# A change to a kernel

A Trainium2 kernel in raw Bass. Each change is traced through the code before it is run; then its result is given, and at the end why.

## The inputs

From the reference program:

~~~python
D_MODEL = 1024
BATCH = 1
SEQ = 256
DEPTH = 1
HEAD_DIM = 64
N_HEADS_MOBA = 8
N_HEADS_SB = 8
D_MOBA = N_HEADS_MOBA * HEAD_DIM
D_SB = N_HEADS_SB * HEAD_DIM
MOBA_BLOCK = 256
MOBA_TOP_K = 3
Q_CHUNK = 128
ROPE_THETA = 500000.0
ROPE_DIM = HEAD_DIM // 4
D_FF = 2816
FFN_RES = 0.5
EPS = 1e-6
D_IN = 3 * D_MOBA + 3 * D_SB + 2 * D_MODEL
NEG = -1e30
DEPTH_2 = 2
CHUNK = 64
N_MEM = 256
A_GROUPS = 4
A_GROUP_DIM = 128
A_WIDTH = A_GROUPS * A_GROUP_DIM
A_BLOCK = 128
FOX_HEADS = 8
FOX_HEAD_DIM = 64
FOX_WIDTH = FOX_HEADS * FOX_HEAD_DIM
Q_BLOCK = 128
POOL_WINDOWS = (2, 4, 8, 16)
POOL_GROUP_DIM = 128
POOL_WIDTH = len(POOL_WINDOWS) * POOL_GROUP_DIM
CONV_WIDTH = 512
CONV_K = 3
MIX_WIDTH = 1024
EVEN_IN = 2 * A_WIDTH + 3 * FOX_WIDTH + FOX_HEADS
ODD_IN = POOL_WIDTH + 3 * CONV_WIDTH
XA_HEADS = 4
XA_HEAD_DIM = 128
XA_WIDTH = XA_HEADS * XA_HEAD_DIM
D_FF_2 = -(-(8 * D_MODEL) // (3 * 256)) * 256
N_EVEN = (DEPTH_2 + 1) // 2
N_ODD = DEPTH_2 // 2
def setup_inputs(seed=0):
    out = dict(first_inputs(seed))
    for name, value in second_inputs(seed + 1).items():
        if name != "x":
            out[name + "_2"] = value
    return out
def setup_inputs(seed=0):
    import zlib
    import numpy as np
    out = dict(_drawn_inputs(seed))
    spreads = {}
    factors = {'b_gate': 8.0,
     'g_xa_2': 8.0,
     'g_mem_2': 5.558,
     'xa_gq_2': 8.0,
     'xa_gk_2': 8.0,
     'e_g_qn_2': 5.912,
     'e_g_kn_2': 5.207,
     'o_s_pool_2': 2.95}
    for name, (base, spread) in spreads.items():
        noise = np.random.default_rng([zlib.crc32(name.encode()), seed]).standard_normal(out[name].shape)
        drawn = base * np.exp(spread * noise) if base else spread * noise
        out[name] = __import__('jax').numpy.asarray(drawn.astype(out[name].dtype))
    for name, factor in factors.items():
        out[name] = (out[name] * factor).astype(out[name].dtype)
    return out
~~~

## The kernel

This version passes the check below. Parts that the changes do not touch are left out, as marked.

~~~python
from contextlib import ExitStack
import numpy as np
import concourse.bass as bass
from concourse import mybir
from concourse.alu_op_type import AluOpType as ALU
F32 = mybir.dt.float32
F32R = mybir.dt.float32r
I32 = mybir.dt.int32
U16 = mybir.dt.uint16
ACT = mybir.ActivationFunctionType
AX = mybir.AxisListType
P = 128
T = 256
NT = T // P
D = 1024
KT = D // P
FF = 2816
FC = 256
NFC = FF // FC
NEG = -1e30
EPS = 1e-6
ROPE_HALF = 8
POOL_WINDOWS = (2, 4, 8, 16)
UNIT = 1024
# ... lines 25 to 30 stand in the diff
          ("xq0", 4), ("xo0", 4), ("ffn2", 66), ("o_in", 16), ("o_out", 8), ("xq1", 4), ("xo1", 4), ("ffn3", 66)]
FIRST = {}
TOTAL = 0
for _name, _count in STREAM:
    FIRST[_name] = TOTAL
    TOTAL += _count
NFFN = 2 * NRAW
# ... lines 38 to 66 left out
def shape_constants():
    idx = np.arange(P)
    ident = np.eye(P, dtype=np.float32)
# ... lines 70 to 95 left out
def two_block_kernel(nc, d, out):
    ctx = ExitStack()
    with ctx:
        def sb(name, shape, dt=F32):
            return ctx.enter_context(nc.sbuf_tensor("sb_" + name, shape, dt))
        def sem(name):
            return ctx.enter_context(nc.semaphore(name))
        raw = sb("raw", [P, NRAW, UNIT])
        wh = sb("wh", [P, NSPLIT, UNIT], F32R)
        wl = sb("wl", [P, NSPLIT, UNIT], F32R)
        x = sb("x", [P, NT, D])
        aTh = sb("aTh", [P, KT, T], F32R)
        aTl = sb("aTl", [P, KT, T], F32R)
# ... lines 109 to 123 left out
        ident = sb("ident", [P, P])
        tri = sb("tri", [P, P])
        ones = sb("ones", [P, 384])
# ... lines 127 to 135 left out
        ssq = sb("ssq", [P, 24])
# ... lines 137 to 159 left out
        gf = gates[:, :, :].rearrange("p t c -> p (t c)")
        final_gain = zf[:, 0:D]
        gvB = z[:, 1, 5, :]
        raws = [raw[:, i, :] for i in range(NRAW)]
        for t, m in ((0, 2), (0, 4), (1, 2)):
            raws.append(z[:, t, m:m + 2, :].rearrange("p m c -> p (m c)"))
        mem_x = gf[:, 0:NT * D].rearrange("p (t c) -> p t c", t=NT)
        kTm = [gf[:, D * l:D * l + D].rearrange("p (h t) -> p h t", h=4) for l in range(2)]
        memT = gf[:, NT * D:].rearrange("p (k t) -> p k t", k=KT)
# ... lines 169 to 175 stand in the diff
        planesT = probs[:, 3, :].bitcast(U16)
        hT = probsT[:, 0, :].rearrange("p (k t) -> p k t", k=2)
        hT_halves = probsT[:, 0, :].bitcast(U16).rearrange("p (k t r h) -> p h k t r", k=2, t=NT, h=2)
        soft = shared[:, 0:768].rearrange("p (s c) -> p s c", s=2)
# ... lines 180 to 191 left out
        bank = [ctx.enter_context(nc.psum_tensor(f"bank{i}", [P, 512], F32)) for i in range(8)]
        def kview(ap):
            return ap.rearrange("(k p) n -> p k n", p=P)
        ffn_w = [tuple(kview(d[n][l]) for n in names) for names, l in (
# ... lines 196 to 201 left out
        FFN_FIRST_BANK = [2, 4, 2, 2]
# ... lines 203 to 206 left out
        MEM1_FILL = 4
        AFTER_OUT = (2, 4, 5, 7, 8)
        loaded = [sem(f"loaded{i}") for i in range(NFFN)]
# ... lines 210 to 223 stand in the diff
        x_pre = sem("x_pre")
        xt_psum = sem("xt_psum")
        a_high = sem("a_high")
        a_low = sem("a_low")
        ssq_done = sem("ssq_done")
# ... lines 229 to 255 left out
        ident_in = sem("ident_in")
# ... lines 257 to 344 left out
        xv = d["x"][0].rearrange("(t p) c -> p t c", p=P)
        block = ctx.enter_context(nc.Block())
        @block.sync
        def _(sp):
# ... lines 349 to 352 left out
            def free_raw(u, c=0):
                if not isinstance(c, int):
                    sp.wait_ge(low_done, u - NFFN + 1 + 6 * c)
                    return
                u += 6 * c
                if BEFORE[u] is not None:
                    sp.wait_ge(low_done, BEFORE[u] + 1)
                if u in Z_FREE:
                    sp.wait_ge(units_used, Z_FREE[u])
            def load_square(u, w, k0, n0):
                free_raw(u)
                for j in range(2):
                    sp.dma_start(raws[SLOT[u]][:, 512 * j:512 * j + 512],
                                 w[:, k0 + j, n0:n0 + 512]).then_inc(loaded[SLOT[u]], 16)
# ... lines 367 to 369 left out
            def load_quarters(u, w):
                for i, (kq, h) in enumerate(QUARTERS):
                    free_raw(u + i)
                    for j in range(2):
                        dst = raws[SLOT[u + i]][:, 512 * j:512 * j + 512].rearrange("p (k n) -> p k n", k=2)
                        k0 = 4 * kq + 2 * j
                        sp.dma_start(dst, w[:, k0:k0 + 2, 256 * h:256 * h + 256]).then_inc(loaded[SLOT[u + i]], 16)
            def load_gate_up(u, f, i, chunk, c=0):
                free_raw(u, c)
                dst = raws[SLOT[u]].rearrange("p (k g n) -> p g k n", k=2, g=2)
                for g in range(2):
                    sp.dma_start(dst[:, g], ffn_w[f][g][:, 2 * i:2 * i + 2, bass.ds(FC * chunk, FC)])\
                      .then_inc(loaded[SLOT[u]], 16)
            def load_down(u, f, k, c=0):
                free_raw(u, c)
                for j in range(2):
                    sp.dma_start(raws[SLOT[u]][:, 512 * j:512 * j + 512],
                                 ffn_w[f][2][:, bass.ds(k, 1), 512 * j:512 * j + 512])\
# ... lines 388 to 422 stand in the diff
            for m, n0 in enumerate(W_IN_COLS):
                load_chunk(FIRST["w_in"] + 4 * m, w_in, n0)
            for n in range(2):
# ... lines 426 to 437 left out
            for m, n0 in enumerate(E_IN_COLS):
                load_chunk(FIRST["e_in"] + 4 * m, e_in, n0)
# ... lines 440 to 457 left out
            for n in range(2):
                for t in range(NT):
                    sp.wait_ge(x_ready, 32 + 2 * n + t + 1)
                    sp.dma_start(ov[:, t, 512 * n:512 * n + 512], x[:, t, 512 * n:512 * n + 512])\
                      .then_inc(stored, 16)
            sp.wait_ge(stored, 64)
        @block.gpsimd
        def _(pool):
            links = [0]
            def link(ins):
                links[0] += 1
                ins.then_inc(pool_chain, 1)
                pool.wait_ge(pool_chain, links[0])
            pool.memset(zeros[:].bitcast(F32), 0.0).then_inc(const_set, 1)
            pool.memset(half_neg[:], -0.5).then_inc(const_set, 1)
            pool.memset(wf_hl_flat[:, 16 * KT:].bitcast(F32), 0.0).then_inc(const_set, 1)
            pool.memset(ones[:], 1.0).then_inc(const_set, 1)
            pool.wait_ge(const_set, 4)
            def token_rstd(stat, n):
                pool.wait_ge(ssq_done, 2 * (n + 1))
                c = slice(2 * stat, 2 * stat + 2)
                link(pool.tensor_scalar(msq[:, c], ssq[:, c], 1.0 / D, EPS, ALU.mult, ALU.add))
                pool.tensor_tensor(rstd[:, c], msq[:, c], half_neg[:, 0:2], ALU.pow).then_inc(rstd_ready, 1)
            def head_rstd(n, slot, count, width, scaled=False):
                pool.wait_ge(hssq_done, n + 1)
                a, b = (1.0, width * EPS) if scaled else (1.0 / width, EPS)
# ... lines 484 to 494 stand in the diff
                           allow_slow_non_contiguous=True).then_inc(pos_in, 16)
            fr = d["c_inv_freq"]
            pool.dma_start(invf[:], bass.AP(fr.tensor, fr.offset, [[0, P], [1, ROPE_HALF]])).then_inc(pos_in, 16)
# ... lines 498 to 500 left out
            link(pool.tensor_copy(pos_f[:], pos_i[:]))
            for t in range(NT):
                ins = pool.tensor_scalar(ang[:, t, :], invf[:], pos_f[:, t:t + 1], None, ALU.mult)
            link(ins)
            MAGIC = 1.5 * 2.0 ** 23
            for _ in range(2):
                link(pool.tensor_scalar(turn[:], ang[:], float(1.0 / (2.0 * np.pi)), MAGIC, ALU.mult, ALU.add))
                link(pool.tensor_scalar(turn[:], turn[:], MAGIC, None, ALU.subtract))
                link(pool.tensor_copy(turn_h[:], turn[:]))
                link(pool.tensor_tensor(turn_l[:], turn[:], turn_h[:].bitcast(F32), ALU.subtract))
# ... lines 511 to 517 left out
            for i in range(4):
                pool.wait_ge(units_used, 30 + 6 * i)
                pool.dma_start(gates[:, 0, 512 * i:512 * i + 512], bass.AP(bg.tensor, bg.offset + 512 * i, [[0, P], [1, 512]]))\
                    .then_inc(bias_in, 16)
            pool.wait_ge(units_used, 54)
            pool.dma_start(tri[:], d["c_tri"]).then_inc(consts_in, 16)
            pool.dma_start(causal[:], d["c_causal"]).then_inc(consts_in, 16)
            pool.wait_ge(units_used, 60)
# ... lines 526 to 528 left out
            pool.tensor_scalar(turn_p[:], turn_p[:], -1.0, float(np.pi / 2), ALU.mult, ALU.add).then_inc(cos_arg, 1)
# ... lines 530 to 537 left out
            for i in range(4):
                pool.wait_ge(units_used, FIRST["ffn1"] + 9 + 6 * i)
                pool.dma_start(memT[:, 2 * i:2 * i + 2, :], d["h_memT"][:, 2 * i:2 * i + 2, :]).then_inc(memt_in, 16)
                pool.wait_ge(units_used, FIRST["ffn1"] + 12 + 6 * i)
                pool.dma_start(mem_x[:, :, 256 * i:256 * i + 256], mv[:, :, 256 * i:256 * i + 256]).then_inc(mem_in, 16)
            for i in range(2):
                pool.wait_ge(units_used, FIRST["ffn1"] + 36 + 6 * i)
                pool.dma_start(final_gain[:, 512 * i:512 * i + 512], bass.AP(fn.tensor, fn.offset + 512 * i, [[0, P], [1, 512]]))\
                    .then_inc(fin_in, 16)
            pool.wait_ge(units_used, FIRST["ffn1"] + 48)
# ... lines 548 to 571 left out
        def _(act):
            links = [0]
            def link(ins):
                links[0] += 1
                ins.then_inc(act_chain, 1)
                act.wait_ge(act_chain, links[0])
            def copy(dst, src, scale=1.0):
                return act.activation(dst, src, ACT.Copy, scale=scale)
            def split(u, c=0):
                u = u + LEAD
                if isinstance(c, int):
                    u, c = u + 6 * c, 0
                    if u >= TOTAL:
                        return
                act.wait_ge(loaded[SLOT[u]], 32 * NTH[u] + 32 * c)
                if u >= NSPLIT:
                    act.wait_ge(units_used, u - NSPLIT + 1 + 6 * c)
                copy(wh[:, u % NSPLIT, :], raws[SLOT[u]]).then_inc(high_done, 1)
            def splits(u, n):
                for i in range(n):
                    split(u + i)
            def xt_high_pair(norm, g):
                col = NORM_FILL[norm][1]
                act.wait_ge(xt_psum, 4 * (norm - 1) + g + 1)
                for j in range(2):
                    copy(aTh[:, 2 * g + j, :], bank[6 + g % 2][:, T * j:T * j + T],
                         vecs[:, col + 2 * g + j:col + 2 * g + j + 1]).then_inc(a_high, 1)
# ... lines 599 to 605 stand in the diff
            def token_ssq(stat, src):
                for t in range(NT):
                    junk_free()
                    squares[0] += 1
                    act.activation(junk[:], src[:, t, :], ACT.Square,
                                   accum_out=ssq[:, 2 * stat + t:2 * stat + t + 1]).then_inc(ssq_done, 1)
# ... lines 612 to 617 left out
            def ffn(f, tail=None):
# ... lines 619 to 623 left out
                def ht_step(n, dst):
                    act.wait_ge(ht_psum, 2 * f + n)
                    copy(dst, bank[6][:, :]).then_inc(ht_high, 1)
# ... lines 627 to 631 left out
                def turned_step(c):
                    act.wait_ge(hT_joined, (NFC - 2) * f + c)
                    copy(hTh[:, :, :], hT).then_inc(ht_high, 1)
                def turn_hidden():
                    act.dma_start_transpose(planesT.rearrange("p (b r) -> p b r", r=P), planes).then_inc(planes_turned, 16)
                def body(c, turned, tail_chunk=False):
# ... lines 638 to 642 left out
                    act.wait_ge(units_used, u + 8 + 6 * c)
# ... lines 644 to 655 left out
                        splits(u - 2, 2)
                    xt_high(norm, 1)
                split(u)
                if f > 0:
# ... lines 660 to 669 stand in the diff
                    body(c, True)
                body(NFC - 2, True, True)
                ht_step(2, aTh[:, 6:8, :])
# ... lines 673 to 704 stand in the diff
            xt_high(1, 1)
            split(u0)
            token_ssq(1, x)
# ... lines 708 to 714 left out
            def qt_evac(at, k, scale):
                act.wait_ge(at.qt_psum, 2 * k + 1)
                copy(qkT[:, k, 0:2, :], bank[QT_BANKS[k]][:, :], scale).then_inc(at.qt_evac_a, 1)
            def mix_high(m):
                act.wait_ge(units_used, u0 + 4 * m + 4)
                copy(z[:, 0, m, :], bank[W_IN_BANKS[m]][:, :], rs(1, 0)).then_inc(mix_evac_a, 1)
# ... lines 721 to 743 left out
            def pt_step(at, i, width, src=bank[6]):
# ... lines 745 to 747 left out
                copy(probsT[:, i % 2, 0:width], src[:, 0:width]).then_inc(at.pt_evac, 1)
            def y_step(at, i, kt0):
# ... lines 750 to 753 left out
                copy(yTh[:, kt0 + j, :], bank[7][:, T * (j % 2):T * (j % 2) + T]).then_inc(at.y_high, 1)
# ... lines 755 to 800 left out
            def merged_high(half):
                for g in (2 * half, 2 * half + 1):
                    act.wait_ge(mgt_psum, g + 1)
                    copy(yTh[:, 2 * g:2 * g + 2, :], bank[MERGED_BANKS[g]][:, :]).then_inc(mgt_high, 1)
# ... lines 805 to 808 left out
            def memory_high():
                act.wait_ge(memt_in, 64)
                for k in range(KT):
                    col = COL["g_mem_2"] + k
                    copy(yTh[:, k, :], memT[:, k, :], vecs[:, col:col + 1]).then_inc(m0_high, 1)
# ... lines 814 to 819 left out
            def evac(n_units, bank_, stat, dst, done, func=ACT.Copy, tiles=(0,)):
                act.wait_ge(units_used, n_units)
# ... lines 822 to 825 left out
            def head_squares(src, done, dst=junk[:]):
# ... lines 827 to 832 left out
                act.activation(dst.rearrange("p (t c) -> p t c", t=NT), src, ACT.Square).then_inc(sq_done, 1)
# ... lines 834 to 841 left out
            copy(wf_hl[:, :, 0:8], wf[:, :, :]).then_inc(wf_high, 1)
# ... lines 843 to 886 left out
            def memory_high_1(i):
                act.wait_ge(units_used, u0 + 17 + i)
                for k in (2 * i, 2 * i + 1):
                    col = COL["g_mem_2"] + KT + k
                    copy(aTh[:, k, :], memT[:, k, :], vecs[:, col:col + 1]).then_inc(a_high, 1)
# ... lines 892 to 897 left out
            for g in range(2):
                act.wait_ge(ya_psum, g + 1)
                copy(yTh[:, 2 * g:2 * g + 2, :], bank[6 + g][:, :]).then_inc(ya_high, 1)
# ... lines 901 to 911 left out
            def cross(l):
# ... lines 913 to 919 left out
                for h in range(2):
                    act.wait_ge(units_used, u + 3 + h)
                    c = slice(256 * h, 256 * h + 256)
                    copy(z[:, 0, 0, c], bank[4 - 4 * h][:, 0:256], rs(norm, 0)).then_inc(even_evac_a, 1)
# ... lines 924 to 927 left out
                for i in range(7):
# ... lines 929 to 940 left out
                    if 3 <= i:
                        act.wait_ge(at.pv_psum, 4 * l + i - 2)
                        copy(yTh[:, i - 3, :], bank[XA_Y_BANKS[(i - 3) % 2]][:, 0:T]).then_inc(at.y_high, 1)
# ... lines 944 to 956 left out
            copy(poolT[:, 0:2, :], bank[4][:, :]).then_inc(pool_evac[0], 1)
# ... lines 958 to 967 left out
            copy(xgT[:, 0:2, 2:258], bank[4][:, :]).then_inc(xgt_evac[0], 1)
# ... lines 969 to 971 left out
            for g in range(2):
                act.wait_ge(yd_ready, g + 1)
                copy(yTh[:, 4 + 2 * g:6 + 2 * g, :], convT[:, 2 * g:2 * g + 2, :]).then_inc(yd_high, 1)
# ... lines 975 to 978 left out
        def _(dve):
            links = [0]
            def link(ins):
                links[0] += 1
                ins.then_inc(dve_chain, 1)
                dve.wait_ge(dve_chain, links[0])
            def rs(stat, t):
                return rstd[:, 2 * stat + t:2 * stat + t + 1]
            def split(u, c=0):
                u = u + LEAD
                if isinstance(c, int):
                    u, c = u + 6 * c, 0
                    if u >= TOTAL:
                        return
                dve.wait_ge(high_done, u + 1 + 6 * c)
                dve.tensor_tensor(wl[:, u % NSPLIT, :], raws[SLOT[u]],
                                  wh[:, u % NSPLIT, :].bitcast(F32), ALU.subtract).then_inc(low_done, 1)
            def splits(u, n):
                for i in range(n):
                    split(u + i)
            def xt_low_pair(norm, g):
                fill, col = NORM_FILL[norm]
                dve.wait_ge(a_high, 8 * fill + 2 * g + 2)
                for j in range(2):
                    k = 2 * g + j
                    dve.scalar_tensor_tensor(aTl[:, k, :], bank[6 + g % 2][:, T * j:T * j + T],
                                             vecs[:, col + k:col + k + 1], aTh[:, k, :].bitcast(F32),
                                             ALU.mult, ALU.subtract).then_inc(a_low, 1)
# ... lines 1007 to 1037 left out
            def ffn(f, done, norm_after, tail=None):
# ... lines 1039 to 1044 left out
                def ht_step(c, low, high):
                    dve.wait_ge(ht_high, NFC * f + c + 1)
                    dve.tensor_tensor(low, bank[6][:, :], high.bitcast(F32), ALU.subtract).then_inc(ht_low, 1)
# ... lines 1048 to 1053 left out
                def turned_step(c):
                    dve.wait_ge(ht_high, NFC * f + c + 1)
                    dve.tensor_tensor(hTl[:, :, :], hT, hTh[:, :, :].bitcast(F32), ALU.subtract).then_inc(ht_low, 1)
                def body(c, turned):
# ... lines 1058 to 1062 left out
                    for i in range(2, 4):
                        split(u + 4 + i, c)
                    mul_step(c + 1)
                    for i in range(2):
# ... lines 1067 to 1075 stand in the diff
                    body(c, True)
                body(NFC - 2, True)
                ht_step(NFC - 1, aTl[:, 6:8, :], aTh[:, 6:8, :])
                if tail is not None:
                    tail()
                split(u + 64)
                hand_over(ffn_alpha[f], [2, 4], [(acc_done, 3 * f + 1), (acc_done, 3 * f + 2), (acc_done, 3 * f + 3),
                                                 (units_used, u + 66)], done, norm_after, [u + 65])
            def first_xt_low(k):
# ... lines 1085 to 1107 stand in the diff
                link(dve.tensor_scalar(vecs[0:64, col:col + 1], vecs[0:64, col:col + 1], 0.125, None, ALU.mult))
                dve.wait_ge(x_in, 32)
            ffn(0, x_ready, 1, before_hand_over)
            u0 = FIRST["w_in"]
            dve.wait_ge(rstd_ready, RSTD_ORDER[1] + 1)
            dve.wait_ge(consts_in, 48)
            def evac(n_units, bank_, stat, dst, done):
                dve.wait_ge(units_used, n_units)
# ... lines 1116 to 1142 left out
            def scores_step(at, heads, i):
# ... lines 1144 to 1146 left out
                if i >= 2:
                    before = heads[i - 2][0]
# ... lines 1149 to 1161 left out
            def weights_step(at, heads, i):
                kind, _ = heads[i]
                n_sb = sum(k == "sb" for k, _ in heads)
                if kind == "sb":
# ... lines 1166 to 1172 left out
                    dve.tensor_tensor(s, s, csum[:, :], ALU.subtract).then_inc(at.arg_done, 1)
# ... lines 1174 to 1179 left out
            def y_step(at, i, kt0):
# ... lines 1181 to 1184 left out
                dve.tensor_tensor(yTl[:, kt0 + j, :], bank[7][:, T * (j % 2):T * (j % 2) + T],
                                  yTh[:, kt0 + j, :].bitcast(F32), ALU.subtract).then_inc(at.y_low, 1)
# ... lines 1187 to 1194 left out
            def gate_b_step(n):
                c = slice(D + 512 * n, D + 512 * n + 512)
                dve.wait_ge(units_used, FIRST["branch_sb"] + 2 * n + 2)
# ... lines 1198 to 1210 left out
            def gate_step(m):
                c = slice(512 * (m - 6), 512 * (m - 6) + 512)
                dve.wait_ge(units_used, u0 + 4 * m + 4)
                for t in reversed(range(NT)):
                    dve.scalar_tensor_tensor(gates[:, t, c], bank[W_IN_BANKS[m] + t][:, :], rs(1, t), gates[:, 0, c],
                                             ALU.mult, ALU.add).then_inc(gate_evac, 1)
# ... lines 1217 to 1245 left out
            def merge(n):
                a, b = slice(512 * n, 512 * n + 512), slice(D + 512 * n, D + 512 * n + 512)
                dve.wait_ge(units_used, FIRST["branch_moba"] + 2 + 2 * n)
                for t in range(NT):
                    link(dve.tensor_tensor(gates[:, t, a], gates[:, t, a], bank[4 - 4 * n + t][:, :], ALU.mult))
                    dve.tensor_tensor(gates[:, t, a], gates[:, t, a], gates[:, t, b], ALU.add).then_inc(mg_ready, 1)
            def merged_low(half):
                for g in (2 * half, 2 * half + 1):
                    dve.wait_ge(mgt_high, g + 1)
                    dve.tensor_tensor(yTl[:, 2 * g:2 * g + 2, :], bank[MERGED_BANKS[g]][:, :],
                                      yTh[:, 2 * g:2 * g + 2, :].bitcast(F32), ALU.subtract).then_inc(mgt_low, 1)
# ... lines 1257 to 1265 left out
            def memory_low():
                for k in range(KT):
                    dve.wait_ge(m0_high, k + 1)
                    col = COL["g_mem_2"] + k
                    dve.scalar_tensor_tensor(yTl[:, k, :], memT[:, k, :], vecs[:, col:col + 1],
                                             yTh[:, k, :].bitcast(F32), ALU.mult, ALU.subtract).then_inc(m0_low, 1)
# ... lines 1272 to 1283 left out
            def head_sums(n, slot, heads, src=junk[:]):
                dve.wait_ge(sq_done, n + 1)
                dve.tensor_reduce(hssq[:, slot, 0:NT * heads], src.rearrange("p (h c) -> p h c", h=NT * heads),
                                  AX.X, ALU.add).then_inc(hssq_done, 1)
# ... lines 1288 to 1303 left out
            dve.tensor_tensor(wf_hl[:, :, 8:16], wf[:, :, :], wf_hl[:, :, 0:8].bitcast(F32), ALU.subtract).then_inc(wf_low, 1)
# ... lines 1305 to 1332 left out
            dve.scalar_tensor_tensor(logf[:, :, :], logf[:, :, :], 0.0, logt[:, :, :], ALU.min, ALU.subtract).then_inc(f_ready, 1)
# ... lines 1334 to 1362 left out
            def memory_low_1(i):
                for k in (2 * i, 2 * i + 1):
                    col = COL["g_mem_2"] + KT + k
                    dve.wait_ge(a_high, 8 * MEM1_FILL + k + 1)
                    dve.scalar_tensor_tensor(aTl[:, k, :], memT[:, k, :], vecs[:, col:col + 1],
                                             aTh[:, k, :].bitcast(F32), ALU.mult, ALU.subtract).then_inc(a_low, 1)
# ... lines 1369 to 1385 left out
            for g in range(2):
                dve.wait_ge(ya_high, g + 1)
                dve.tensor_tensor(yTl[:, 2 * g:2 * g + 2, :], bank[6 + g][:, :], yTh[:, 2 * g:2 * g + 2, :].bitcast(F32),
                                  ALU.subtract).then_inc(ya_low, 1)
# ... lines 1390 to 1405 left out
            def cross(l):
# ... lines 1407 to 1409 left out
                def q_pair(h):
                    dve.wait_ge(units_used, u + 3 + h)
# ... lines 1412 to 1418 left out
                for i in range(7):
# ... lines 1420 to 1439 left out
                    for j in {4: (0, 1), 5: (2,), 6: (3,)}.get(i, ()):
                        dve.wait_ge(at.y_high, 4 * l + j + 1)
                        dve.tensor_tensor(yTl[:, j, :], bank[XA_Y_BANKS[j % 2]][:, 0:T], yTh[:, j, :].bitcast(F32),
                                          ALU.subtract).then_inc(at.y_low, 1)
# ... lines 1444 to 1457 left out
            for g in range(4):
                dve.wait_ge(yc_high, 2 * (g // 2) + 2)
                dve.scalar_tensor_tensor(yTl[:, g, :], bank[6 + g // 2][:, T * (g % 2):T * (g % 2) + T],
                                         vecs[:, COL["o_s_pool_2"] + g:COL["o_s_pool_2"] + g + 1],
                                         yTh[:, g, :].bitcast(F32), ALU.mult, ALU.subtract).then_inc(yc_low, 1)
# ... lines 1463 to 1488 left out
            for g in range(2):
                dve.wait_ge(yd_high, g + 1)
                dve.tensor_tensor(yTl[:, 4 + 2 * g:6 + 2 * g, :], convT[:, 2 * g:2 * g + 2, :],
                                  yTh[:, 4 + 2 * g:6 + 2 * g, :].bitcast(F32), ALU.subtract).then_inc(yd_low, 1)
# ... lines 1493 to 1497 left out
        def _(pe):
            def tok(t):
                return slice(P * t, P * t + P)
# ... lines 1501 to 1504 left out
            def square(u, k0, lh, ll, banks, start, stop, c=0, halfway=None):
                pe.wait_ge(low_done, u + 1 + 6 * c)
                order = [(j, t) for j in range(2) for t in range(NT)]
                for j, t in order:
                    if (j, t) == (1, 0) and halfway is not None:
                        halfway()
                    w = slice(512 * j, 512 * j + 512)
# ... lines 1512 to 1530 stand in the diff
                    if before is not None and i in before:
                        before[i]()
                    second = None
                    if ready is not None:
                        sem_, n = ready
                        if i == 0:
                            pe.wait_ge(sem_, n + 1)
                            second = lambda: pe.wait_ge(sem_, n + 2)
                        else:
                            pe.wait_ge(sem_, n + 2 * i + 2)
                    square(u + i, 2 * i, lh, ll, banks, i == 0, i == 3, halfway=second)
            def transposes(dst, tiles):
                for j in range(2):
                    for t in range(NT):
                        ins = pe.transpose(dst[:, T * j + P * t:T * j + P * t + P], tiles(j, t), ident[:])
                return ins
            def a_ready(norm):
                return a_low, 8 * NORM_FILL[norm][0]
            def xt_half(norm, half):
                fill = NORM_FILL[norm][0]
                for g in (2 * half, 2 * half + 1):
                    if norm in AFTER_OUT and half == 0:
                        pe.wait_ge(x_ready, 4 * (norm - 1) + g + 1)
                    elif g % 2 == 0:
                        pe.wait_ge(x_ready, 4 * (norm - 1) + 2 * half + 2)
# ... lines 1556 to 1568 stand in the diff
                def transpose_hidden(c):
                    for t in range(NT):
                        pe.wait_ge(h_ready, 2 * NFC * f + t + 1 + 2 * c)
                        for j in range(2):
                            ins = pe.transpose(bank[6][:, T * j + P * t:T * j + P * t + P], hid[:, t, tok(j)], ident[:])
                    ins.then_inc(ht_psum, 1)
                def down(u_slot, k, n, t, start, stop, high, low):
# ... lines 1576 to 1585 stand in the diff
                    for n in range(2):
                        for t in range(NT):
# ... lines 1588 to 1600 stand in the diff
                with pe.Fori(1, NFC - 2, 1) as c:
                    pe.wait_ge(h_ready, 2 * NFC * f + 2 + 2 * c)
                    gate_up(c)
# ... lines 1604 to 1608 left out
                gate_up(c)
# ... lines 1610 to 1614 left out
                pe.wait_ge(low_done, u + 66)
                for n in range(2):
                    for t in range(NT):
                        if n == 1 and t == 1 and norm_after is not None:
                            xt_half(norm_after, 0)
                        for k in range(2):
                            ins = down(u + 64 + k, k, n, t, False, k == 1, aTh[:, 6:8, :], aTl[:, 6:8, :])
                            if n == 1 and t == 1:
                                ins.then_inc(units_used, 1)
# ... lines 1624 to 1637 left out
            def qt(at, k, m, ready):
# ... lines 1639 to 1642 left out
                for g in range(2):
                    transposes(bank[QT_BANKS[k] + g], lambda j, t: z[:, t, m, tok(2 * g + j)]).then_inc(at.qt_psum, 1)
# ... lines 1645 to 1766 left out
            def km_transposes(l, n_normed):
                pe.wait_ge(heads_normed, n_normed)
                for g in range(2):
                    transposes(bank[6 + g], lambda j, t: kz[l][:, t, tok(2 * g + j)]).then_inc(km_psum, 1)
# ... lines 1771 to 1830 left out
            for i in range(12):
                if i == 0:
# ... lines 1833 to 1837 left out
                    for g in range(2):
                        transposes(bank[6 + g], lambda j, t: z[:, t, 2, tok(2 * g + j)]).then_inc(ya_psum, 1)
# ... lines 1840 to 1988 left out
    return {"h_xT": k_tiles(inputs["x"][0].T), "h_memT": k_tiles(inputs["mem_2"][0].T),
            "h_vecs": np.concatenate(vecs, axis=1), "h_wsT": inputs["e_w_s_2"][0].transpose(2, 0, 1)}
# ... lines 1991 to 2005 left out
~~~

## The check

Each version is built for the chip and then run in the instruction-level simulator with its race detector on. The run must end, and the outputs must be finite and agree with the reference within bounds. A version can fail by a data race, a semaphore race, a deadlock, NaN or inf, wrong values, a read of memory that it has not written, or a refusal by the build. The simulator fills memory that was never written with NaN and refuses most reads of bytes that still belong to an earlier tile.

## Change 1, to the kernel above

~~~diff
--- before.py
+++ after.py
@@ -25,6 +25,7 @@
 NRAW = 3
 NSPLIT = 6
 WARM_UP = 8
+FRONT = [(0, 0), (1, 0), (0, 1), (0, 2), (0, 3), (1, 1), (1, 2), (1, 3)]
 LEAD = 4
 STREAM = [("ffn0", 66), ("w_in", 40), ("branch_sb", 4), ("branch_moba", 4), ("w_out", 8),
           ("ffn1", 66), ("mem_k0", 4), ("mem_v0", 4), ("e_in", 20), ("mem_k1", 4), ("mem_v1", 4), ("e_out", 8),
@@ -169,7 +170,6 @@
         band = gf[:, NT * D:NT * D + 4 * 384].rearrange("p (g t) -> p g t", g=4)
         wpool = gf[:, NT * D + 4 * 384:].rearrange("p (g d) -> p g d", g=4)
         xT = gf[:, 0:KT * T].rearrange("p (k t) -> p k t", k=KT)
-        xsq = gf[:, KT * T:2 * KT * T]
         hid = scores[:, :, 0:FC]
         hid_halves = scores[:, :, :].bitcast(U16).rearrange("p t (c h) -> p h t c", h=2)[:, :, :, 0:FC]
         planes = probs[:, 2, :].bitcast(U16)
@@ -210,14 +210,11 @@
         high_done = sem("high_done")
         low_done = sem("low_done")
         units_used = sem("units_used")
-        xt_in = [sem(f"xt_in{i}") for i in range(3)]
+        xt_in = [sem(f"xt_in{i}") for i in range(5)]
         x_in = sem("x_in")
         vecs_in = sem("vecs_in")
-        xsq_done = sem("xsq_done")
-        xsq_added = sem("xsq_added")
-        xsq_psum = sem("xsq_psum")
         memt_in = sem("memt_in")
-        first_loaded = sem("first_loaded")
+        first_loaded = [sem("first_loaded0"), sem("first_loaded1")]
         first_high = sem("first_high")
         first_low = sem("first_low")
         x_ready = sem("x_ready")
@@ -388,35 +385,43 @@
                       .then_inc(loaded[SLOT[u]], 16)
             def load_ffn(f):
                 u = FIRST[f"ffn{f}"]
-                for i in range(4):
-                    if f == 0 and i == 0:
-                        load_first_unit()
-                    else:
-                        load_gate_up(u + i, f, i, 0)
-                    if f == 0 and i == 0:
-                        sp.dma_start(xT[:, 2:4, :], d["h_xT"][:, 2:4, :]).then_inc(xt_in[1], 16)
-                    if f == 0 and i == 1:
-                        sp.dma_start(xT[:, 4:KT, :], d["h_xT"][:, 4:KT, :]).then_inc(xt_in[2], 16)
-                if f == 0:
-                    sp.dma_start(ident[:], d["c_ident"]).then_inc(ident_in, 16)
                 def load_pass(c):
                     for i in range(4):
                         load_gate_up(u + 4 + i, f, i, c + 1, c)
                     for k in range(2):
                         load_down(u + 8 + k, f, 2 * c + k, c)
-                load_pass(0)
                 if f == 0:
-                    for t in range(NT):
-                        sp.dma_start(x[:, t, :], xv[:, t, :]).then_inc(x_in, 16)
+                    load_front()
+                else:
+                    for i in range(4):
+                        load_gate_up(u + i, f, i, 0)
+                    load_pass(0)
                 with sp.Fori(1, NFC - 1, 1) as c:
                     load_pass(c)
                 for k in range(2):
                     load_down(u + 64 + k, f, 2 * (NFC - 1) + k)
-            def load_first_unit():
+            def load_xt(n, a, b):
+                sp.dma_start(xT[:, a:b, :], d["h_xT"][:, a:b, :]).then_inc(xt_in[n], 16)
+            def load_front():
+                for u in range(2):
+                    load_early_unit(u, FRONT[u][0])
+                for u in range(2, 5):
+                    load_xt(u, 2 * u - 2, 2 * u)
+                    load_gate_up(u, 0, FRONT[u][1], FRONT[u][0])
+                load_gate_up(5, 0, FRONT[5][1], FRONT[5][0])
+                sp.dma_start(ident[:], d["c_ident"]).then_inc(ident_in, 16)
+                for t in range(NT):
+                    sp.dma_start(x[:, t, :], xv[:, t, :]).then_inc(x_in, 16)
+                for u in range(6, 8):
+                    load_gate_up(u, 0, FRONT[u][1], FRONT[u][0])
+                for k in range(2):
+                    load_down(8 + k, 0, k)
+            def load_early_unit(u, chunk):
+                n0 = FC * chunk
                 for k in range(2):
                     for g in range(2):
-                        sp.dma_start(raw[:, 0, 512 * k + FC * g:512 * k + FC * g + FC], ffn_w[0][g][:, k, 0:FC])\
-                          .then_inc(first_loaded if k == 0 else loaded[0], 16)
+                        sp.dma_start(raws[u][:, 512 * k + FC * g:512 * k + FC * g + FC], ffn_w[0][g][:, k, n0:n0 + FC])\
+                          .then_inc(first_loaded[u] if k == 0 else loaded[u], 16)
             load_ffn(0)
             w_in, w_sb, w_mo = kview(d["w_in"][0]), kview(d["w_branch_sb"][0]), kview(d["w_branch_moba"][0])
             w_o = kview(d["w_out"][0])
@@ -484,11 +489,6 @@
                 link(pool.tensor_scalar(hmsq[:, slot, 0:count], hssq[:, slot, 0:count], a, b, ALU.mult, ALU.add))
                 pool.tensor_tensor(hr[:, slot, 0:count], hmsq[:, slot, 0:count], half_neg[:, 0:count], ALU.pow)\
                     .then_inc(hr_ready, 1)
-            for h in range(2):
-                a = h * KT * T // 2
-                pool.wait_ge(xsq_done, h + 1)
-                link(pool.tensor_tensor(xsq[:, a:a + 2 * T], xsq[:, a:a + 2 * T], xsq[:, a + 2 * T:a + 4 * T], ALU.add))
-                pool.tensor_tensor(xsq[:, a:a + T], xsq[:, a:a + T], xsq[:, a + T:a + 2 * T], ALU.add).then_inc(xsq_added, 1)
             token_rstd(0, 0)
             pool.wait_ge(units_used, 12)
             pool.dma_start(pos_i[:], d["positions"].rearrange("b (t p) -> p (b t)", p=P),
@@ -599,7 +599,7 @@
             def xt_high(norm, half):
                 for g in (2 * half, 2 * half + 1):
                     xt_high_pair(norm, g)
-            squares = [NT]
+            squares = [0]
             def junk_free():
                 if squares[0]:
                     act.wait_ge(ssq_done, squares[0])
@@ -660,10 +660,16 @@
                     token_ssq(norm, x)
                     load_tables(SILU_SET)
                 split(u + 1)
+                if f == 0:
+                    split(u + 2)
+                    act.wait_ge(x_in, 32)
+                    token_ssq(norm, x)
                 rstd_known(norm)
-                act.wait_ge(units_used, u + 4)
+                act.wait_ge(units_used, u + 4 if f > 0 else u + 5)
                 silu_step(0, FFN_FIRST_BANK[f])
-                splits(u + 2, 2)
+                if f > 0:
+                    split(u + 2)
+                split(u + 3)
                 ht_step(1, hTh[:, :, :])
                 body(0, False)
                 with act.Fori(1, NFC - 2, 1) as c:
@@ -673,32 +679,32 @@
                 if tail is not None:
                     tail()
                 splits(u + 64, 2)
-            act.dma_start(xT[:, 0:2, :], d["h_xT"][:, 0:2, :]).then_inc(xt_in[0], 16)
             act.dma_start(vecs[:], d["h_vecs"]).then_inc(vecs_in, 16)
+            for k in range(2):
+                act.dma_start(xT[:, k, :], d["h_xT"][:, k, :]).then_inc(xt_in[k], 16)
             load_tables(SILU_SET)
-            def first_xt_high(a, b):
+            def first_xt_high(n, a, b):
+                act.wait_ge(xt_in[n], 16)
                 for k in range(a, b):
                     copy(aTh[:, k, :], xT[:, k, :], vecs[:, k:k + 1]).then_inc(a_high, 1)
-            def first_squares(h):
-                a = h * KT * T // 2
-                act.activation(xsq[:, a:a + 4 * T], gf[:, a:a + 4 * T], ACT.Square).then_inc(xsq_done, 1)
+            def early_split(u, k):
+                c = slice(512 * k, 512 * k + 512)
+                if k == 0:
+                    act.wait_ge(first_loaded[u], 32)
+                else:
+                    act.wait_ge(loaded[u], 32)
+                copy(wh[:, u, c], raws[u][:, c]).then_inc(first_high if k == 0 else high_done, 1)
             act.wait_ge(vecs_in, 16)
-            act.wait_ge(xt_in[0], 16)
-            first_xt_high(0, 1)
-            act.wait_ge(first_loaded, 32)
-            copy(wh[:, 0, 0:512], raw[:, 0, 0:512]).then_inc(first_high, 1)
-            first_xt_high(1, 2)
-            act.wait_ge(loaded[0], 32)
-            copy(wh[:, 0, 512:UNIT], raw[:, 0, 512:UNIT]).then_inc(high_done, 1)
-            act.wait_ge(xt_in[1], 16)
-            first_xt_high(2, 4)
-            split(1 - LEAD)
-            act.wait_ge(xt_in[2], 16)
-            first_xt_high(4, KT)
+            for k in range(2):
+                first_xt_high(k, k, k + 1)
+                early_split(0, k)
+            for k in range(2):
+                early_split(1, k)
+            first_xt_high(2, 2, 4)
             split(2 - LEAD)
-            first_squares(0)
+            first_xt_high(3, 4, 6)
             split(3 - LEAD)
-            first_squares(1)
+            first_xt_high(4, 6, KT)
             ffn(0)
             u0 = FIRST["w_in"]
             xt_high(1, 0)
@@ -1067,9 +1073,11 @@
                         split(u + 8 + i, c)
                 splits(u, 2)
                 if f == 0:
-                    first_sums()
+                    split(u + 2)
                 mul_step(0, FFN_FIRST_BANK[f])
-                splits(u + 2, 2)
+                if f > 0:
+                    split(u + 2)
+                split(u + 3)
                 ht_step(0, hTl[:, :, :], hTh[:, :, :])
                 body(0, False)
                 with dve.Fori(1, NFC - 2, 1) as c:
@@ -1085,23 +1093,24 @@
                 dve.wait_ge(a_high, k + 1)
                 dve.scalar_tensor_tensor(aTl[:, k, :], xT[:, k, :], vecs[:, k:k + 1], aTh[:, k, :].bitcast(F32),
                                          ALU.mult, ALU.subtract).then_inc(a_low, 1)
-            first_xt_low(0)
-            dve.wait_ge(first_high, 1)
-            dve.tensor_tensor(wl[:, 0, 0:512], raw[:, 0, 0:512], wh[:, 0, 0:512].bitcast(F32), ALU.subtract)\
-               .then_inc(first_low, 1)
-            first_xt_low(1)
-            dve.wait_ge(high_done, 1)
-            dve.tensor_tensor(wl[:, 0, 512:UNIT], raw[:, 0, 512:UNIT], wh[:, 0, 512:UNIT].bitcast(F32), ALU.subtract)\
-               .then_inc(low_done, 1)
+            def early_split(u, k):
+                c = slice(512 * k, 512 * k + 512)
+                dve.wait_ge(first_high if k == 0 else high_done, u + 1)
+                dve.tensor_tensor(wl[:, u, c], raws[u][:, c], wh[:, u, c].bitcast(F32), ALU.subtract)\
+                   .then_inc(first_low if k == 0 else low_done, 1)
+            for k in range(2):
+                first_xt_low(k)
+                early_split(0, k)
+            for k in range(2):
+                early_split(1, k)
             first_xt_low(2)
             first_xt_low(3)
-            split(1 - LEAD)
-            for k in range(4, KT):
-                first_xt_low(k)
-            splits(2 - LEAD, 2)
-            def first_sums():
-                dve.wait_ge(xsq_psum, 1)
-                dve.tensor_copy(ssq[:, 0:NT], bank[7][:, 0:16:8]).then_inc(ssq_done, NT)
+            split(2 - LEAD)
+            first_xt_low(4)
+            first_xt_low(5)
+            split(3 - LEAD)
+            first_xt_low(6)
+            first_xt_low(7)
             def before_hand_over():
                 dve.wait_ge(vecs_in, 16)
                 col = COL["e_g_qn_2"]
@@ -1512,19 +1521,19 @@
                     ins = products(bank[banks + t][:, :], lh[:, k0 + j, tok(t)], ll[:, k0 + j, tok(t)],
                                    wh[:, u % NSPLIT, w], wl[:, u % NSPLIT, w], start and j == 0, stop and j == 1)
                 ins.then_inc(units_used, 1)
-            def first_unit():
+            def early_unit(u, banks):
                 for k in range(2):
-                    pe.wait_ge(first_high if k == 0 else high_done, 1)
+                    pe.wait_ge(first_high if k == 0 else high_done, u + 1)
                     pe.wait_ge(a_high, k + 1)
                     w = slice(512 * k, 512 * k + 512)
                     for t in range(NT):
-                        pe.matmul(bank[FFN_FIRST_BANK[0] + t][:, :], aTh[:, k, tok(t)], wh[:, 0, w], start=k == 0, stop=False)
+                        pe.matmul(bank[banks + t][:, :], aTh[:, k, tok(t)], wh[:, u, w], start=k == 0, stop=False)
                     pe.wait_ge(a_low, k + 1)
                     for t in range(NT):
-                        pe.matmul(bank[FFN_FIRST_BANK[0] + t][:, :], aTl[:, k, tok(t)], wh[:, 0, w], start=False, stop=False)
-                    pe.wait_ge(first_low if k == 0 else low_done, 1)
+                        pe.matmul(bank[banks + t][:, :], aTl[:, k, tok(t)], wh[:, u, w], start=False, stop=False)
+                    pe.wait_ge(first_low if k == 0 else low_done, u + 1)
                     for t in range(NT):
-                        ins = pe.matmul(bank[FFN_FIRST_BANK[0] + t][:, :], aTh[:, k, tok(t)], wl[:, 0, w], start=False, stop=False)
+                        ins = pe.matmul(bank[banks + t][:, :], aTh[:, k, tok(t)], wl[:, u, w], start=False, stop=False)
                 ins.then_inc(units_used, 1)
             def chunk(u, banks, ready=None, lh=aTh, ll=aTl, before=None, begun=0):
                 for i in range(begun, 4):
@@ -1556,13 +1565,6 @@
                     if g >= 2:
                         pe.wait_ge(a_low, 8 * fill + 2 * g - 2)
                     transposes(bank[6 + g % 2], lambda j, t: x[:, t, tok(2 * g + j)]).then_inc(xt_psum, 1)
-            def sum_squares():
-                pe.wait_ge(xsq_added, 2)
-                for t in range(NT):
-                    for h in range(2):
-                        a = h * KT * T // 2 + P * t
-                        ins = pe.matmul(bank[7][:, 8 * t:8 * t + 8], xsq[:, a:a + P], ones[:, 0:8], start=h == 0, stop=h == 1)
-                ins.then_inc(xsq_psum, 1)
             def ffn(f, norm_after):
                 u, norm = FIRST[f"ffn{f}"], FFN_NORM[f]
                 acc = [[bank[2 + 2 * n + t] for n in range(2)] for t in range(NT)]
@@ -1576,10 +1578,10 @@
                     w = slice(512 * n, 512 * n + 512)
                     return products(acc[t][n][:, :], high[:, k, tok(t)], low[:, k, tok(t)],
                                     wh[:, u_slot % NSPLIT, w], wl[:, u_slot % NSPLIT, w], start, stop)
-                def gate_up(c, halfway=None):
-                    for i in range(4):
-                        if i == 2 and halfway is not None:
-                            halfway()
+                def gate_up(c, before=None, at=2, begun=0):
+                    for i in range(begun, 4):
+                        if i == at and before is not None:
+                            before()
                         square(u + 4 + i, 2 * i, aTh, aTl, 0, i == 0, i == 3, c)
                 def down_unit(c, k, start=False):
                     pe.wait_ge(low_done, u + 9 + k + 6 * c)
@@ -1588,13 +1590,14 @@
                             ins = down(u + 8 + k, k, n, t, start, False, hTh, hTl)
                     ins.then_inc(units_used, 1)
                 if f == 0:
-                    first_unit()
-                    chunk(u, FFN_FIRST_BANK[f], a_ready(norm), begun=1)
-                    sum_squares()
+                    early_unit(0, FFN_FIRST_BANK[f])
+                    early_unit(1, 0)
+                    chunk(u + 1, FFN_FIRST_BANK[f], a_ready(norm), begun=1)
                     pe.wait_ge(ident_in, 16)
+                    gate_up(0, lambda: transpose_hidden(0), 3, 1)
                 else:
                     chunk(u, FFN_FIRST_BANK[f], a_ready(norm), before={1: lambda: xt_half(norm, 1)})
-                gate_up(0, lambda: transpose_hidden(0))
+                    gate_up(0, lambda: transpose_hidden(0))
                 pe.wait_ge(ht_low, NFC * f + 1)
                 down_unit(0, 0, True)
                 down_unit(0, 1)
~~~

### Trace

1. The hunks in order.
- FRONT: eight (chunk, square) pairs.
- The `xsq` view is dropped.
- Semaphores: `xt_in` grows from 3 to 5, `first_loaded` becomes a pair, and `xsq_done`, `xsq_added`, `xsq_psum` go.
- SP: `load_front` replaces the first loads of ffn0; units 0 and 1 go through `load_early_unit` into `raws[0]`, `raws[1]`.
- Pool: the xsq adds go.
- ACT: `squares = [0]`, `token_ssq` inside ffn for f == 0, the wait for `u + 5`, the split order, the prologue.
- DVE: the prologue, the split order, `first_sums` gone.
- PE: `early_unit(u, banks)`, `sum_squares` gone, `gate_up` with `before`, `at`, `begun`.

2. Which unit does each consumer take? FRONT gives unit 0 = chunk 0 square 0, unit 1 = chunk 1 square 0, units 2 to 4 = chunk 0 squares 1 to 3, units 5 to 7 = chunk 1 squares 1 to 3. On PE, `early_unit(0, 2)` takes unit 0 and `early_unit(1, 0)` unit 1. `chunk(u + 1, 2, ..., begun=1)` calls `square(u + i, 2 * i, ...)` with u = 1: units 2, 3, 4 with k0 = 2, 4, 6. `gate_up(0, ..., 3, 1)` calls `square(u + 4 + i, ...)` for i = 1..3: units 5, 6, 7 into bank 0. All match FRONT.

3. Loader arguments. `load_gate_up(u, 0, FRONT[u][1], FRONT[u][0])` has signature `(u, f, i, chunk, c=0)`: i is the square, chunk the chunk, c = 0, so `free_raw(u, 0)`. `bass.ds(FC * chunk, FC)` with integer chunk 0 is what the old `load_gate_up(u + i, f, i, 0)` used, and with integer chunk 1 what the old `load_pass(0)` used. Down units 8 and 9 are `load_down(8 + k, 0, k)`, as load_pass(0) gave.

4. Load counts. An early unit issues four DMAs: two on `first_loaded[u]` (32) and two on `loaded[u]` (32). A usual unit adds 32 to `loaded[SLOT[u]]`. Old unit 0 likewise put half on `first_loaded` and 32 on `loaded[0]`, so NTH counts stay right for slot 0. For unit 1 `loaded[1]` gains 32, as before. SLOT is not printed; old code used `raw[:, 0]` and `loaded[0]` for unit 0. If SLOT[1] were not 1, later counts would break; does anything show it? NFFN = 2 * NRAW = 6, six raw buffers, and `sp.wait_ge(low_done, u - NFFN + 1 + 6 * c)` frees unit u on unit u-6, so the FFN ring of six is u mod 6 in the loops. SLOT[1] = 1 follows. Can two DMA groups be mixed on `loaded[1]`? The next use is unit 7, which waits for low_done of unit 1.

5. Does SP's order deadlock? Units 0 to 5 need no freeing. Then ident and x are issued. Unit 6 waits for low_done 1, unit 7 for 2, units 8 and 9 for 3 and 4. Those come from early splits, units 2 and 3, needing only loads already issued. xT[2:4], [4:6], [6:8] go on `xt_in[2..4]` by `load_xt(u, 2u-2, 2u)`; xT[0], xT[1] come on ACT's queue on `xt_in[0]`, `xt_in[1]`. All eight planes are written and each semaphore reaches 16.

6. Are the raw slots 3 to 5 (parts of `z`) and `xT` in `gf` free at this time? The old code already had units 3 to 5 in those slots. Units 6 and 7 reuse slots 0 and 1 only after low_done, with DVE finished reading and, through high_done, ACT finished too.

7. ACT high_done order. Early 0 posts first_high 1, high_done 1; early 1 gives 2 and 2; unit 2 gives 3, unit 3 gives 4. In ffn (LEAD 4): `split(u)` is unit 4, `split(u + 1)` unit 5, `split(u + 2)` unit 6, then after silu `split(u + 3)` unit 7. Lines 644 to 659 are partly hidden, yet `split(u)` and `if f > 0:` are visible. Unit 6 needs `units_used >= 1` (6 - 6 + 1), unit 7 needs 2. Both come from early units on PE. wh has six slots: unit 6 overwrites slot 0, used by early_unit(0), which increments once at its last matmul. Matmuls complete in order, so that is sound.

8. DVE: early 0, 1, units 2, 3, then `splits(u, 2)` = 4, 5, then `split(u + 2)` = 6, then mul_step, then unit 7. wl for unit 6 is written after high_done 7, which followed units_used 1 on ACT, so PE finished with wl slot 0. The a_low order is k = 0..7; the waits on a_high k+1 match ACT's order 0, 1, (2,3), (4,5), (6,7).

9. Prologue cycle test. ACT: xT0, early 0 half 0, xT1, early 0 half 1, early 1 both, xT 2-3, unit 2, xT 4-5, unit 3, xT 6-7, none waiting on PE. DVE follows ACT. PE's early_unit(1) waits first_high 2, high_done 2, first_low 2, low_done 2. The `first_high`/`high_done` counters come from one engine in order, so a value names one unit. In `early_unit`, `high_done >= u + 1` for half 1 is right.

10. PE square readiness: `chunk` with `ready = (a_low, 8*fill)` waits at i = 1 for 2*1+2 = 4, then 6, 8. But with u + 1, square(2) waits low_done 3. By i = 3 a_low 8 is known, so gate_up squares with k0 up to 6 are covered. Bank 0 and 1 accumulation: `early_unit(1, 0)` uses start at k == 0 and then gate_up i = 1..3 gives start False and stop at i = 3. Between them chunk works on banks 2 and 3. PSUM flags act per bank, so interleaved groups in banks 0/1 and 2/3 do not clear each other. Bank 6 takes transposes.

11. units_used accounting. Old: units 0-3 then gate_up of 4-7. New: early 0 → 1, early 1 → 2, chunk units 2, 3, 4 → 5, gate_up 5, 6, 7 → 8. `act.wait_ge(units_used, u + 5)` before silu of chunk 0 in banks 2 and 3: at 5 chunk 0 is complete. Does DVE's `mul_step(0, 2)` have its own units_used wait? Its body is hidden; it multiplies by a silu that ACT produces, and ACT posts that after 5. A DVE wait at `u + 4` would be weaker only if mul did not wait on silu, which the data needs.

12. Does the transposing deadlock? `gate_up(0, lambda: transpose_hidden(0), 3, 1)` calls transpose before i = 3, unit 7. transpose_hidden(0) waits h_ready 1 and 2, from DVE's mul_step(0), which needs silu from ACT, which needs units_used 5, already given, and rstd. Before silu ACT needs split(u+2) = unit 6 (units_used 1, load of 6 needs low_done 1), `x_in` 32, ssq, and rstd_known. DVE before mul_step needs unit 6's high. No wait on unit 7. PE's squares 5 and 6 need low_done 6 and 7, both produced before mul_step. ACT unit 7 comes after silu, DVE unit 7 after mul; PE reaches square 7 after transpose. Had `at` stayed 2, that also would hold; no cycle here.

13. Statistic chain. `token_ssq(norm, x)` with norm FFN_NORM[0], taken as 0: it writes ssq columns 0, 1 and increments ssq_done twice; `token_rstd(0, 0)` waits `ssq_done >= 2`. Previously `first_sums` incremented by NT = 2, same total. `squares = [NT]` counted those two, and now starts at 0 and counts them in token_ssq, so later junk_free values are unchanged: first call `if squares[0]` skips, second waits 1. But is norm 0 for f = 0? The old `a_ready(norm)` with NORM_FILL[norm] served the prologue fill, and `rstd_known(norm)` was fed by token_rstd(0, 0), both fitting stat 0.

14. The mean-square was of xT; now of x rows. Same sum. `x_in` reaches 32 from two 16s on one semaphore, and the wait asks the full 32. x is first written there; who else touches x early? hand_over, later, and DVE keeps `dve.wait_ge(x_in, 32)`. `junk` is a buffer, written by ACT only here. Square in the SILU set: the Trainium skill on ScalarE says cheap functions fill every set and that a load is normally placed; the old `first_squares` used Square with the same tables.

15. Removed waits. Pool's `xsq_done`, PE's `xsq_added`, DVE's `xsq_psum` vanish with their increments. sum_squares read `ones`; Pool's const_set is untouched. Did sum_squares order anything else? Bank 7 was read by first_sums; later writers of bank 7 now meet no earlier reader. PE's `ident_in` wait now stands before gate_up, ahead of transpose. Pool's bias DMAs into `gates[:, 0, 0:2048]` overlap xT = gf[0:2048], and wait `units_used >= 30`; readers of xT are ACT and DVE prologues whose a_low 8 PE awaited before unit 4, so units_used 30 follows them.

16. Mid-loop and last trip: body(0) waits `u + 8 + 6c` on ACT: after unit 7 is used, units_used is 8, as before. `ht_step(1, hTh)` waits ht_psum 1, posted by transpose before unit 7. ACT issues split(u+3) first (unit 7), whose load waits low_done 2 and slot waits units_used 2. Fori trips use load_pass(c) from c = 1, unchanged: unit 10 onward waits low_done 10 - 6 + 1 + ..., intact.

17. hid region: `hid = scores[:, :, 0:FC]`, silu staging hidden; silu for chunk 1 in body(0) reads banks 0 and 1 after units_used 8, so early start of bank 0 meets no reader: nothing reads banks 0/1 before. In gate_up(1), waiting h_ready is unchanged.

18. Engine legality: Square on x SBUF, Copy into F32R wh halves `[:, u, c]`, DVE subtract of the same shapes, DMA of [128, 256] slices; xT[:, k, :] is 2-D. Each operand form has a counterpart of the same kind in the removed lines. FP values: early unit splits match.

19. Weighing. Nothing found fails in the printed lines. The riskiest access is the early accumulation of chunk 1 in banks 0 and 1 before chunk 0 ends, closed by `start=k == 0` there and `begun=1` in gate_up; the next is the rstd chain, closed by `act.wait_ge(x_in, 32)`. Remaining doubt lies in hidden lines such as mul_step and silu_step. The forecast is that the version passes.

Verdict before the run: it passes the check (chance of passing: 85 in 100).

### Result

The version passed the check. It also gave the right result on a Trainium2 chip.

## Why change 1 passed

A near version failed with a semaphore race:

~~~text
SemaphoreRace: Activation (I-1179) waits for semaphore $117 first_loaded >= 32, which can be met by SP (I-52) (incremented it to 16), SP (I-53) (incremented it to 32) and also by SP (I-56) (incremented it to 48), SP (I-57) (incremented it to 64): on hardware the wait may pass after either.
~~~

From that version to this one:

~~~diff
--- before.py
+++ after.py
@@ -215,5 +215,5 @@
         vecs_in = sem("vecs_in")
         memt_in = sem("memt_in")
-        first_loaded = sem("first_loaded")
+        first_loaded = [sem("first_loaded0"), sem("first_loaded1")]
         first_high = sem("first_high")
         first_low = sem("first_low")
@@ -422,5 +422,5 @@
                     for g in range(2):
                         sp.dma_start(raws[u][:, 512 * k + FC * g:512 * k + FC * g + FC], ffn_w[0][g][:, k, n0:n0 + FC])\
-                          .then_inc(first_loaded if k == 0 else loaded[u], 16)
+                          .then_inc(first_loaded[u] if k == 0 else loaded[u], 16)
             load_ffn(0)
             w_in, w_sb, w_mo = kview(d["w_in"][0]), kview(d["w_branch_sb"][0]), kview(d["w_branch_moba"][0])
@@ -691,5 +691,5 @@
                 c = slice(512 * k, 512 * k + 512)
                 if k == 0:
-                    act.wait_ge(first_loaded, 32 * u + 32)
+                    act.wait_ge(first_loaded[u], 32)
                 else:
                     act.wait_ge(loaded[u], 32)
~~~

The easiest place to break is the front load. SP issues `load_early_unit` for units 0 and 1 with no wait on low_done between them, so all eight DMAs can be in flight together. ACT must know that the first half of unit 0 has landed before `copy(wh[:, u, c], raws[u][:, c])`.

This version gives each unit its own counter. The loader posts `.then_inc(first_loaded[u] if k == 0 else loaded[u], 16)`, and ACT waits with `act.wait_ge(first_loaded[u], 32)`. Only the two k = 0 DMAs of one unit can make that 32.

The near version had a single `first_loaded`, with unit 0 waiting for 32 and unit 1 for 64. Its message says the wait for 32 can be met by I-52 and I-53 and also by I-56 and I-57. These are likely the k = 0 pairs of units 0 and 1. Partial completions of four DMAs could therefore add up to 32 before unit 0's data is complete.

The deciding rule is in the Trainium skill's DMA page, and the message reports its breach: where DMAs in flight share one semaphore, a wait for less than their full count is not safe, because the later one's early engine completions can fill the count. The two k = 0 DMAs of one unit may share `first_loaded[u]`, since ACT waits for their full 32.

`loaded[u]` is also per unit. Its next load, unit 6 or 7, likely waits for low_done 1 or 2 (`BEFORE` is not printed), after ACT's wait has passed.

The trace in hindsight. The forecast was right, but the trace did not test the deciding risk. Step 4 counted "two on `first_loaded[u]` (32)" and asked about mixing only for `loaded[1]`. It did not ask what two units in flight on one `first_loaded` would do, and step 19 ranked the banks and the rstd chain as riskiest.

Step 18 is false: "Each operand form has a counterpart of the same kind in the removed lines". The new Square call uses `accum_out`, which the removed `first_squares` lacked; it stands in the unchanged `token_ssq`. Step 14's "written by ACT only here" is false too: ACT's `head_squares` has `dst=junk[:]` as its default.

Steps 4 and 5 inferred SLOT and BEFORE, step 11 guessed at the hidden mul_step, and step 13 took FFN_NORM[0] as 0. The pass settles that these doubts caused no failure in the simulator; the chip run gave the right result.

To carry over. When a prologue load is repeated for a second unit without a wait between the two, check that each unit's DMAs post to their own semaphore; on a shared one, a wait for less than the full count does not tell which unit has landed.
